# Row sums of the gathered experts brought back through split float32r matmuls instead of float32 ones

A Trainium2 kernel in raw Bass, reviewed for correctness before it was run.

## The reference

~~~python
import math
import jax
import jax.numpy as jnp
from jax import lax
import numpy as np
D_MODEL = 2048
BATCH = 1
SEQ = 256
DEPTH = 1
HEAD_DIM = 128
LRU_BLOCKS = 6
LRU_BD = 128
LRU_W = LRU_BLOCKS * LRU_BD
LRU_C = 8.0
CONV_W = 4
SWA_HEADS = 6
SWA_W = SWA_HEADS * HEAD_DIM
DILATED_PATTERNS = ((128, 1), (512, 4), (2048, 16))
SB_HEADS = 4
SB_W = SB_HEADS * HEAD_DIM
MIX_W = LRU_W + SWA_W + SB_W
IN_W = 2 * LRU_W + 3 * SWA_W + 3 * SB_W
Q_BLOCK = 128
REL_BUCKETS = 32
REL_MAX_DIST = 2048
PEER_HEADS = 8
PEER_NKEYS = 128
PEER_EXPERTS = PEER_NKEYS * PEER_NKEYS
PEER_DQ = 256
PEER_TOPK = 16
TOK_BLOCK = 128
NEG_INF = -1e30
EPS = 1e-6
kernel_name = "hybrid_lru_dilated_stickbreak_peer_block"
def rms_norm(x, g):
    xf = x.astype(jnp.float32)
    y = xf * lax.rsqrt(jnp.mean(xf * xf, axis=-1, keepdims=True) + EPS)
    return (y * g.astype(jnp.float32)).astype(x.dtype)
def t5_bucket(dist):
    dist = np.asarray(dist, np.int32)
    max_exact = REL_BUCKETS // 2
    large = max_exact + (np.log(np.maximum(dist, 1) / max_exact)
                         / np.log(REL_MAX_DIST / max_exact)
                         * (REL_BUCKETS - max_exact)).astype(np.int32)
    large = np.minimum(large, REL_BUCKETS - 1)
    return np.where(dist < max_exact, dist, large).astype(np.int32)
def causal_depthwise_conv(x, w, b):
    C = x.shape[-1]
    y = lax.conv_general_dilated(x, w[:, None, :].astype(x.dtype), window_strides=(1,),
                                 padding=[(CONV_W - 1, 0)],
                                 dimension_numbers=('NWC', 'WIO', 'NWC'),
                                 feature_group_count=C)
    return y + b.astype(x.dtype)
def rg_lru(xa, w_rec, b_rec, w_in, b_in, lam):
    B, S, C = xa.shape
    xf = xa.astype(jnp.float32)
    xb = xf.reshape(B, S, LRU_BLOCKS, LRU_BD)
    r = jax.nn.sigmoid(jnp.einsum('bsnj,njk->bsnk', xb, w_rec.astype(jnp.float32)).reshape(B, S, C)
                       + b_rec.astype(jnp.float32))
    i = jax.nn.sigmoid(jnp.einsum('bsnj,njk->bsnk', xb, w_in.astype(jnp.float32)).reshape(B, S, C)
                       + b_in.astype(jnp.float32))
    log_a = -LRU_C * r * jax.nn.softplus(-lam.astype(jnp.float32))
    a = jnp.exp(log_a)
    u = jnp.sqrt(-jnp.expm1(2.0 * log_a)) * (i * xf)
    def combine(left, right):
        a_l, b_l = left
        a_r, b_r = right
        return a_l * a_r, a_r * b_l + b_r
    _, h = lax.associative_scan(combine, (a, u), axis=1)
    return h.astype(xa.dtype)
def dilated_attention(q, k, v, rel_bias):
    B, S, H, Dh = q.shape
    nb = S // Q_BLOCK
    scale = Dh ** -0.5
    pats = []
    for (w, d) in DILATED_PATTERNS:
        offs = d * np.arange(w // d + 1, dtype=np.int32)
        bias = rel_bias[t5_bucket(offs)].T.astype(jnp.float32)
        pats.append((jnp.asarray(offs), bias))
    def block(bi):
        t0 = bi * Q_BLOCK
        qb = lax.dynamic_slice_in_dim(q, t0, Q_BLOCK, axis=1)
        tpos = t0 + jnp.arange(Q_BLOCK)
        lses, outs = [], []
        for offs, bias in pats:
            pos = tpos[:, None] - offs[None, :]
            valid = pos >= 0
            posc = jnp.maximum(pos, 0)
            kg = jnp.take(k, posc, axis=1)
            vg = jnp.take(v, posc, axis=1)
            logits = jnp.einsum('bqhd,bqkhd->bhqk', qb, kg).astype(jnp.float32) * scale
            logits = logits + bias[None, :, None, :]
            logits = jnp.where(valid[None, None], logits, NEG_INF)
            m = jnp.max(logits, axis=-1, keepdims=True)
            p = jnp.exp(logits - m)
            s = jnp.sum(p, axis=-1, keepdims=True)
            o = jnp.einsum('bhqk,bqkhd->bqhd', (p / s).astype(vg.dtype), vg).astype(jnp.float32)
            lses.append((m + jnp.log(s))[..., 0])
            outs.append(o)
        wts = jax.nn.softmax(jnp.stack(lses, axis=0), axis=0)
        wts = jnp.transpose(wts, (0, 1, 3, 2))[..., None]
        return jnp.sum(wts * jnp.stack(outs, axis=0), axis=0).astype(q.dtype)
    out = lax.map(block, jnp.arange(nb))
    return jnp.transpose(out, (1, 0, 2, 3, 4)).reshape(B, S, H, Dh)
def stick_breaking_attention(q, k, v):
    B, S, H, Dh = q.shape
    nb = S // Q_BLOCK
    scale = Dh ** -0.5
    spos = jnp.arange(S)
    def block(bi):
        t0 = bi * Q_BLOCK
        qb = lax.dynamic_slice_in_dim(q, t0, Q_BLOCK, axis=1)
        z = jnp.einsum('bqhd,bshd->bhqs', qb, k).astype(jnp.float32) * scale
        tpos = t0 + jnp.arange(Q_BLOCK)
        causal = spos[None, :] < tpos[:, None]
        log1m = jnp.where(causal, jax.nn.log_sigmoid(-z), 0.0)
        after = lax.cumsum(log1m, axis=3, reverse=True) - log1m
        A = jnp.where(causal, jnp.exp(jax.nn.log_sigmoid(z) + after), 0.0)
        return jnp.einsum('bhqs,bshd->bqhd', A.astype(v.dtype), v)
    out = lax.map(block, jnp.arange(nb))
    return jnp.transpose(out, (1, 0, 2, 3, 4)).reshape(B, S, H, Dh)
def hybrid_mixer(h, w_in, conv_w, conv_b, w_rec, b_rec, w_gi, b_gi, lam, rel_bias,
                 g_lru, g_swa, g_sb, w_out):
    B, S, _ = h.shape
    z = h @ w_in
    cuts = np.cumsum([LRU_W, LRU_W, SWA_W, SWA_W, SWA_W, SB_W, SB_W]).tolist()
    xa, ga, qb, kb, vb, qc, kc, vc = jnp.split(z, cuts, axis=-1)
    xa = causal_depthwise_conv(xa, conv_w, conv_b)
    ya = rg_lru(xa, w_rec, b_rec, w_gi, b_gi, lam) * jax.nn.gelu(ga)
    hs = lambda t, n: t.reshape(B, S, n, HEAD_DIM)
    yb = dilated_attention(hs(qb, SWA_HEADS), hs(kb, SWA_HEADS), hs(vb, SWA_HEADS),
                           rel_bias).reshape(B, S, SWA_W)
    yc = stick_breaking_attention(hs(qc, SB_HEADS), hs(kc, SB_HEADS),
                                  hs(vc, SB_HEADS)).reshape(B, S, SB_W)
    y = jnp.concatenate([rms_norm(ya, g_lru), rms_norm(yb, g_swa), rms_norm(yc, g_sb)], axis=-1)
    return y @ w_out
def peer_ffn(h, wq, subkeys, u_tab, v_tab):
    B, S, D = h.shape
    T = B * S
    hf = h.reshape(T, D)
    q = (hf @ wq).reshape(T, PEER_HEADS, 2, PEER_DQ // 2)
    s = jnp.einsum('thcd,hckd->thck', q, subkeys).astype(jnp.float32)
    v_top, i_top = lax.top_k(s, PEER_TOPK)
    cand_s = (v_top[:, :, 0, :, None] + v_top[:, :, 1, None, :]).reshape(T, PEER_HEADS, -1)
    cand_i = (i_top[:, :, 0, :, None] * PEER_NKEYS + i_top[:, :, 1, None, :]).reshape(T, PEER_HEADS, -1)
    best_s, best_pos = lax.top_k(cand_s, PEER_TOPK)
    ids = jnp.take_along_axis(cand_i, best_pos, axis=-1)
    g = jax.nn.softmax(best_s, axis=-1)
    nblk = T // TOK_BLOCK
    HK = PEER_HEADS * PEER_TOPK
    def block(args):
        xb, idb, gb = args
        ub = jnp.take(u_tab, idb, axis=0)
        act = jax.nn.gelu(jnp.einsum('tkd,td->tk', ub, xb).astype(jnp.float32))
        vb = jnp.take(v_tab, idb, axis=0)
        return jnp.einsum('tk,tkd->td', (gb * act).astype(xb.dtype), vb)
    y = lax.map(block, (hf.reshape(nblk, TOK_BLOCK, D), ids.reshape(nblk, TOK_BLOCK, HK),
                        g.reshape(nblk, TOK_BLOCK, HK)))
    return y.reshape(B, S, D)
def setup_inputs(seed: int = 0) -> dict:
    key = jax.random.key(seed)
    ks = jax.random.split(key, 24)
    D = D_MODEL
    f32 = jnp.float32
    def nrm(k, shape, s):
        return jax.random.normal(k, shape, f32) * s
    u = jax.random.uniform(ks[13], (DEPTH, LRU_W), f32, minval=0.9, maxval=0.999)
    sig = u ** (1.0 / LRU_C)
    lam = jnp.log(sig) - jnp.log1p(-sig)
    return {
        "x": nrm(ks[0], (BATCH, SEQ, D), 1.0),
        "c": nrm(ks[1], (BATCH, D), 1.0),
        "w_mod": nrm(ks[2], (DEPTH, D, 6 * D), 0.5 * D ** -0.5),
        "b_mod": nrm(ks[3], (DEPTH, 6 * D), 0.02),
        "norm_mix": 1.0 + nrm(ks[4], (DEPTH, D), 0.02),
        "norm_ffn": 1.0 + nrm(ks[5], (DEPTH, D), 0.02),
        "w_in": nrm(ks[6], (DEPTH, D, IN_W), D ** -0.5),
        "conv_w": nrm(ks[7], (DEPTH, CONV_W, LRU_W), CONV_W ** -0.5),
        "conv_b": nrm(ks[8], (DEPTH, LRU_W), 0.02),
        "lru_w_rec": nrm(ks[9], (DEPTH, LRU_BLOCKS, LRU_BD, LRU_BD), LRU_BD ** -0.5),
        "lru_b_rec": nrm(ks[10], (DEPTH, LRU_W), 0.02),
        "lru_w_in": nrm(ks[11], (DEPTH, LRU_BLOCKS, LRU_BD, LRU_BD), LRU_BD ** -0.5),
        "lru_b_in": nrm(ks[12], (DEPTH, LRU_W), 0.02),
        "lru_lambda": lam,
        "rel_bias": nrm(ks[14], (REL_BUCKETS, SWA_HEADS), 0.1),
        "gnorm_lru": 1.0 + nrm(ks[15], (DEPTH, LRU_W), 0.02),
        "gnorm_swa": 1.0 + nrm(ks[16], (DEPTH, SWA_W), 0.02),
        "gnorm_sb": 1.0 + nrm(ks[17], (DEPTH, SB_W), 0.02),
        "w_out": nrm(ks[18], (DEPTH, MIX_W, D), MIX_W ** -0.5),
        "peer_wq": nrm(ks[19], (DEPTH, D, PEER_HEADS * PEER_DQ), D ** -0.5),
        "peer_subkeys": nrm(ks[20], (DEPTH, PEER_HEADS, 2, PEER_NKEYS, PEER_DQ // 2), (PEER_DQ // 2) ** -0.5),
        "peer_u": nrm(ks[21], (DEPTH, PEER_EXPERTS, D), D ** -0.5),
        "peer_v": nrm(ks[22], (DEPTH, PEER_EXPERTS, D), 1.0),
        "final_norm": 1.0 + nrm(ks[23], (D,), 0.02),
    }
def reference(x, c, w_mod, b_mod, norm_mix, norm_ffn, w_in, conv_w, conv_b,
              lru_w_rec, lru_b_rec, lru_w_in, lru_b_in, lru_lambda, rel_bias,
              gnorm_lru, gnorm_swa, gnorm_sb, w_out, peer_wq, peer_subkeys,
              peer_u, peer_v, final_norm):
    cs = jax.nn.silu(c)
    for l in range(DEPTH):
        mod = cs @ w_mod[l] + b_mod[l]
        sh1, sc1, g1, sh2, sc2, g2 = [m[:, None, :] for m in jnp.split(mod, 6, axis=-1)]
        h = rms_norm(x, norm_mix[l]) * (1.0 + sc1) + sh1
        x = x + g1 * hybrid_mixer(h, w_in[l], conv_w[l], conv_b[l], lru_w_rec[l], lru_b_rec[l],
                                  lru_w_in[l], lru_b_in[l], lru_lambda[l], rel_bias,
                                  gnorm_lru[l], gnorm_swa[l], gnorm_sb[l], w_out[l])
        h = rms_norm(x, norm_ffn[l]) * (1.0 + sc2) + sh2
        x = x + g2 * peer_ffn(h, peer_wq[l], peer_subkeys[l], peer_u[l], peer_v[l])
    return rms_norm(x, final_norm)
_drawn_inputs = setup_inputs
def setup_inputs(seed=0):
    import zlib
    import numpy as np
    out = dict(_drawn_inputs(seed))
    spreads = {}
    factors = {'norm_mix': 3.73,
     'conv_b': 2.819,
     'lru_b_rec': 31.574,
     'lru_b_in': 24.613,
     'rel_bias': 3.337,
     'gnorm_lru': 96.27,
     'gnorm_swa': 99.625,
     'gnorm_sb': 124.255,
     'final_norm': 23.201,
     'norm_ffn': 18.718}
    for name, (base, spread) in spreads.items():
        noise = np.random.default_rng([zlib.crc32(name.encode()), seed]).standard_normal(out[name].shape)
        drawn = base * np.exp(spread * noise) if base else spread * noise
        out[name] = jnp.asarray(drawn.astype(out[name].dtype))
    for name, factor in factors.items():
        out[name] = (out[name] * factor).astype(out[name].dtype)
    return out
~~~

## The kernel before

This version passed the check below.

Parts that the change does not touch are left out, as marked.

~~~python
from contextlib import ExitStack
import concourse.bass as bass
import numpy as np
from concourse import mybir
P = 128
F32 = mybir.dt.float32
F32R = mybir.dt.float32r
I32 = mybir.dt.int32
U32 = mybir.dt.uint32
ALU = mybir.AluOpType
ACT = mybir.ActivationFunctionType
AX = mybir.AxisListType
T = 256
TT = T // P
D = 2048
KD = D // P
EPS = 1e-6
LRU_N, SWA_H, SB_H = 6, 6, 4
CONV_W = 4
LRU_C = 8.0
HEAD_SCALE = 128.0 ** -0.5
PATTERNS = ((128, 1), (512, 4), (2048, 16))
BUCKETS, MAX_DIST = 32, 2048
NEG_INF = -1e30
TAKEN = -3.0e38
PEER_H, TOPK = 8, 16
HC = 2 * PEER_H
NB = 128
XA, QC, KC, VC, QB, KB, VB, GA, NZ = 0, 6, 10, 14, 18, 24, 30, 36, 42
N_OUT = NZ
N_WQ = N_OUT + KD
N_U = N_WQ + KD
W_RING = 4
N_SLAB = KD
# ... lines 35 to 38 left out
M_ALL = M_G2 + KD
M_RING0 = 6
M_RING = 4
M_MID = 36
OUT_ORDER = (*range(12, 16), *range(0, 12))
LAST = 3
# ... lines 45 to 47 left out
PICKS = PEER_H * TOPK
REP = 4
SET_T = P // REP
SETS = N1 // SET_T
SET_G = PICKS // REP
TAKES = (("u", 0), ("u", 1), ("v", 0), ("u", 2), ("v", 1), ("v", 2))
N_TAKES = len(TAKES) * SET_G
ACT_RING = 24
EARLY = 20
HELD = 48
BATCH = 8
V_RING = 8
LAST_V = 4
GT = 4
SPREADS = N0 // GT
HOT_RING = 3
S0_TAKES = 36
U_TAKES = (0, 1, 0, 1, 0, 4) + (7, 7, 7, 7, 7, 6, 6, 5, 4, 4)
V_TAKES = N_TAKES - S0_TAKES - sum(U_TAKES)
G2_TAKE = 136
Y_BANKS = tuple(range(2, 8))
assert HELD % BATCH == 0 and NB % BATCH == 0 and N0 % GT == 0
PAR = {}
# ... lines 71 to 76 left out
N_PAR = _at
CST = {"ident": (0, P), "iota": (P, P)}
N_CST = 2 * P
MIX = {"after": (0, P), "strict": (P, T), "bar": (P + T, T), "times": (P + 2 * T, T)}
N_MIX = P + 3 * T
N_SHIFT = T + P
class Steps:
# ... lines 84 to 89 left out
    def settle(self, n=None):
        self.engine.wait_ge(self.sem, self.n if n is None else n)
def hybrid_block(nc, xT, xrow, fnorm, par, cst, mixc, shifts, relb, wmod, wst, lruw, subk, sel, utab, vtab, hrow_dram, rel_dram, res_dram, silu_dram, gain_dram, out):
    ctx = ExitStack()
    with ctx:
        def sem(name):
            return ctx.enter_context(nc.semaphore(name))
        base = (nc.sbuf_base + 31) // 32 * 32
        size = (nc.sbuf_usable_end - base) // 4 - 8
        ctx.enter_context(nc.sbuf_tensor("slab", [P, size], F32))
        def at(name, kb, shape, dt=F32):
            assert kb * 256 + int(np.prod(shape)) <= size, name
            return nc.alloc_sbuf_tensor_at(name, [P, *shape], dt, offset=base + int(kb * 1024))
# ... lines 103 to 171 left out
        assert k <= 157.5
        sel_sb = at("sel_sb", 4.25, [SETS, P])
        gidx_f = at("gidx_f", 5.75, [PICKS])
        gidx = at("gidx", 6.25, [SETS, SET_G], I32)
        gate_rep = at("gate_rep", 6.625, [SETS, SET_G])
        dots = at("dots", 7, [SETS, SET_G])
        pact = at("pact", 7.375, [SETS, SET_G])
        hrow = at("hrow", 189.5, [D])
        hrep = at("hrep", 173.5, [SETS, D])
        yacc = at("yacc", 173.5, [SETS, D])
        act_u = at("act_u", 45.5, [HELD, N0])
        hot_a = at("hot_a", 189.5, [HOT_RING, GT, P])
        hot_b = at("hot_b", 213.5, [HOT_RING, GT, P])
        p0 = at("p0", 77.5, [NB, N0])
        gat = [at(f"gat{i}", kb, [D]) for i, kb in enumerate((197.5, 205.5, 61.5, 69.5))]
        vmore = [at(f"vmore{i}", kb, [D]) for i, kb in enumerate((45.5, 53.5, 157.5, 165.5))]
        csil_back = at("csil_back", 77.5, [D])
        g2_ring = [at(f"g2_ring{i}", 85.5 + 8 * i, [D]) for i in range(G2_RING)]
        ysb = at("ysb", 77.5, [KD, T])
        xf = at("xf", 93.5, [D])
        x2 = at("x2", 101.5, [TT, D])
        g2row = at("g2row", 117.5, [D])
        fnrow = at("fnrow", 125.5, [D])
        diag_g2 = at("diag_g2", 133.5, [KD, P])
        sel_back = at("sel_back", 141.5, [SETS, P])
        def p0_free(kb):
            return -(-int((kb - 77.5) * 256) // N0)
        ps = ctx.enter_context(nc.psum_tensor("ps", [P, 8, 512], F32))
        def banks(b, *shape):
            n = int(np.prod(shape))
            flat = ps[:, b:b + (n + 511) // 512, :].rearrange("p a b -> p (a b)")[:, 0:n]
            names = "abcd"[:len(shape)]
            if len(shape) == 1:
                return flat
            return flat.rearrange(f"p ({' '.join(names)}) -> p {' '.join(names)}",
                                  **{names[i]: shape[i] for i in range(1, len(shape))})
        ps_w = [banks(0, T), banks(1, T)]
        ps_acc = [ps[:, c // 2, (c % 2) * T:(c % 2 + 1) * T] for c in range(N_SLAB)]
        ps_csil = banks(0, KD, P)
        ps_gates = banks(2, 2, LRU_N, T)
        ps_vt = [banks(2, 4, P), banks(3, 4, P), banks(4, 4, P)]
        ps_bz0, ps_bz1 = banks(4, SB_H, T), banks(6, SB_H, P)
        ps_bo = banks(2, SB_H, T)
        ps_l1, ps_l0 = banks(5, SWA_H, T), banks(3, SWA_H, P)
        ps_pt0, ps_pt1 = banks(3, SWA_H, P), banks(5, 2, SWA_H, P)
        ps_so = banks(2, SWA_H, T)
        ps_ssq = [banks(5, 2, T)[:, 0], banks(5, 2, T)[:, 1], banks(6, T)]
        ps_sc = [banks(2 + i, TT, P) for i in range(4)]
        ps_spread = [banks(4 + i, GT, P) for i in range(HOT_RING)]
        ps_y = [ps[:, Y_BANKS[kk // 3], (kk % 3) * N0:(kk % 3 + 1) * N0] for kk in range(KD)]
        ps_u = [ps[:, i, 0:N0] for i in range(2)]
        ps_rep = banks(6, SETS, 2, P)
        row_banks = ((0, 1, 6, 7), (2, 3, 4, 5))
        def act_slot(b):
# ... lines 226 to 264 left out
        def row_of(tensor, slot):
            return tensor[:, slot].rearrange("p k c -> p (k c)")
        def quarter(u):
            return slice(u * 512, (u + 1) * 512)
        def tile_of(tensor, i):
# ... lines 270 to 294 left out
        s_modacc, s_modv, s_acc = sem("mod_tiles_added"), sem("mod_parts"), sem("slab_banks_done")
        s_wmm, s_wev = sem("chunk_products"), sem("chunks_evacuated")
        s_conv, s_gate, s_sig, s_a = sem("conv_done"), sem("gates_in_psum"), sem("sigmoids"), sem("a_and_tanh")
        s_var, s_sqrt, s_gelu = sem("lru_scale_squared"), sem("lru_scale"), sem("gate_branch_done")
        s_vt, s_vev = sem("v_transposed"), sem("v_evacuated")
        s_sl, s_slr, s_sm, s_se, s_sp = (sem("swa_logits"), sem("swa_logits_read"), sem("swa_shifted"),
                                         sem("swa_exp"), sem("swa_probs"))
        s_spt, s_spe, s_so = sem("swa_probs_transposed"), sem("swa_probsT_ready"), sem("swa_out")
        s_bz, s_bzr, s_bln, s_bsp = sem("sb_scores"), sem("sb_scores_read"), sem("sb_log"), sem("sb_softplus")
        s_baf, s_bx, s_bex, s_bp, s_bo = (sem("sb_after"), sem("sb_exponent"), sem("sb_expd"), sem("sb_weights"),
                                          sem("sb_out"))
        s_ya, s_yb, s_yc, s_y = sem("ya_ready"), sem("yb_ready"), sem("yc_ready"), sem("y_normed")
        s_sqk = sem("row_quarters_squared")
        s_sc, s_scr = sem("peer_scores"), sem("peer_scores_read")
        s_gx, s_ge, s_pk, s_pkt, s_pkr = (sem("gate_shifted"), sem("gate_exp"), sem("picks_ready"),
                                          sem("picks_transposed"), sem("picks_read"))
        s_hot, s_gmm, s_gev = sem("one_hots"), sem("gates_spread"), sem("gates_staged")
        s_hps, s_hrow, s_gidx, s_used, s_pact = (sem("h_rows_in_psum"), sem("h_rows"), sem("row_numbers"),
                                                 sem("gathers_used"), sem("row_weights_gelu"))
        s_p0, s_ybank, s_ysb, s_yzero, s_dg2, s_yrow = (sem("weight_batches"), sem("y_banks_done"), sem("y_banks_copied"),
                                                        sem("y_low_columns_zero"), sem("g2_diagonal"), sem("y_rows_in_psum"))
        s_sel, s_selb, s_gidxf, s_rep, s_grep, s_hrowd, s_hrep, s_yg = (
            sem("selection_loaded"), sem("selection_back_loaded"), sem("row_numbers_float"), sem("numbers_spread"),
            sem("gates_by_row"), sem("h_rows_stored"), sem("h_rows_by_set"), sem("row_sums_times_g2"))
        s_xf, s_rstd2, s_o1 = sem("x2_times_norm"), sem("last_rstd"), sem("second_rows_out")
        s_hhi, s_h1 = sem("h_hi_tiles"), sem("h1_tiles")
        s_chi, s_clo = sem("chunk_hi_halves"), sem("chunk_lo_halves")
        s_vmm = sem("v_block_products")
        s_x2, s_o, s_st = sem("x2_quarters"), sem("out_rows"), sem("out_stored")
        block = ctx.enter_context(nc.Block())
        def stretch(engine, n0, n1, body, per=4):
            if n1 - n0 >= 2 * per:
                assert (n1 - n0) % per == 0
                with engine.Fori(0, (n1 - n0) // per) as i:
                    for j in range(per):
                        body((n0 + j) % per, i * per + (n0 + j), i, n0 + j)
            else:
                for n in range(n0, n1):
                    body(n % per, n, 0, n)
        def turns(i, n, ring, per=4):
            return i * (per // ring) + (n // ring + 1)
        @block.sync
        def _(sp):
            sp.dma_start(par_sb[:], par).then_inc(s_par, 16)
            sp.dma_start(cst_sb[:], cst).then_inc(s_cst, 16)
# ... lines 340 to 378 left out
            for m in range(NB):
# ... lines 380 to 384 left out
                else:
                    sp.wait_ge(s_vmm, m - V_RING + 1)
                sp.dma_start(v_slot(m), vnat[:, m, :]).then_inc(s_v[m % V_RING], 16)
            for half in range(2):
# ... lines 389 to 395 left out
        def _(pe):
# ... lines 397 to 402 left out
            def chunk(j, n, i, k, src=hid, between=None, tiles=None, free=None, low=0):
                pe.wait_ge(s_wev, n - 1 if free is None else free)
                pe.wait_ge(s_w[j], turns(i, k, W_RING) * 16)
                for kk in range(KD):
# ... lines 407 to 615 left out
            for b in range(2, EARLY):
                u_chunk((N_U + b) % 4, N_U + b, 0, N_U + b)
                if b == EARLY - 7:
                    pe.wait_ge(s_hrow, 4)
                    turn_picks(0)
                    pe.wait_ge(s_sel, 16)
                    pe.wait_ge(s_gidxf, 1)
                    for s_ in range(SETS):
                        mm(ps_rep[:, s_, 0], sel_sb[:, s_], gidx_f[:], start=True, stop=True, skip_group_check=True)
                        r = mm(ps_rep[:, s_, 1], sel_sb[:, s_], pick_t[:, 0, 2].rearrange("p h k -> p (h k)"),
                               start=True, stop=True, skip_group_check=True)
                    r.then_inc(s_rep, 1)
            turn_picks(1)
            pe.wait_ge(s_gidx, REP)
            pe.wait_ge(s_grep, REP)
            pe.wait_ge(s_pkr, 2)
            def spread(n):
# ... lines 633 to 636 left out
                for t in range(GT):
                    r = mm(ps_spread[r_][:, t, :], hot_a[:, r_, t, :], hot_b[:, r_, t, :], start=True, stop=True)
                r.then_inc(s_gmm, 1)
            for b in range(EARLY, HELD):
                lo, hi = spreads_of(b)
                def between(kk):
                    if kk == KD // 2 - 1:
                        spread(lo)
                    if kk == KD - 1 and hi - lo > 1:
                        spread(lo + 1)
                chunk((N_U + b) % 4, N_U + b, 0, N_U + b, src=h32, low=N1, between=between)
            stretch(pe, N_U + HELD, N_U + NB, u_chunk)
            def v_ready(m):
                pe.wait_ge(s_v[m % V_RING], (m // V_RING + 1) * 16)
                pe.wait_ge(s_p0, m // BATCH + 1)
            def v_tile(m, kk):
                return mm(ps_y[kk], v_slot(m)[:, kk * P:(kk + 1) * P], p0[:, m, :], start=(m == 0 and kk % 3 == 0),
                          stop=(m == NB - 1), skip_group_check=True)
            pe.wait_ge(s_gev, SPREADS)
            for m in range(NB - LAST_V):
                v_ready(m)
                for kk in range(KD):
                    r = v_tile(m, kk)
                r.then_inc(s_vmm, 1)
            def row_sums(u):
                for s_ in range(SETS):
                    pe.wait_ge(s_yg, s_ + 1 if s_ < SETS - 1 else SETS + u)
                    mm(banks(2 * u, 512), sel_back[:, s_], yacc[:, s_, quarter(u)], start=(s_ == 0), stop=False,
                       skip_group_check=True)
            def y_rows(u):
                pe.wait_ge(s_ysb, min(6, (4 * u + 3) // 3 + 1))
                row_sums(u)
                for h in range(TT):
                    for i in range(4):
                        r = mm(ps[:, 2 * u + h, i * P:(i + 1) * P], ysb[:, 4 * u + i, h * P:(h + 1) * P],
                               diag_g2[:, 4 * u + i, :], start=(h > 0), stop=(h > 0 or i == 3), skip_group_check=True)
                    r.then_inc(s_yrow, 1)
            for m in range(NB - LAST_V, NB):
                v_ready(m)
            for j in range(len(Y_BANKS)):
                for m in range(NB - LAST_V, NB):
                    for kk in range(3 * j, min(3 * j + 3, KD)):
                        r = v_tile(m, kk)
                r.then_inc(s_ybank, 1)
                if j == 2:
                    pe.wait_ge(s_dg2, 1)
                    pe.wait_ge(s_yzero, 1)
                    pe.wait_ge(s_selb, 16)
                    pe.wait_ge(s_wev, N_U + NB)
                    y_rows(0)
                if j == 3:
                    y_rows(1)
            y_rows(2)
            y_rows(3)
        @block.scalar
        def _(act):
            A = nc.scalar.activation
            own = Steps(act, s_act)
            act.wait_ge(s_par, 16)
            A(csil, pcol("c"), ACT.Exp, scale=-1.0).then_inc(s_silu_e, 1)
            own.did(A(tiny[0], pcol("lam"), ACT.Abs))
            own.settle()
            A(tiny[1], tiny[0], ACT.Exp, scale=-1.0).then_inc(s_lam, 1)
            for q in range(4):
                act.wait_ge(s_x[q], 16)
                A(squares0[:, 4 * q:4 * q + 4], x0[:, 4 * q:4 * q + 4], ACT.Square).then_inc(s_sq, 1)
            act.wait_ge(s_csps, 1)
            A(csil_row[:], ps_csil.rearrange("p k c -> p (k c)"), ACT.Copy).then_inc(s_csrow, 1)
            def root(n, means):
                act.wait_ge(s_ms, n)
                A(means, means, ACT.Sqrt).then_inc(s_root, 1)
            root(1, ms[:, 0:1, :])
            act.wait_ge(s_relps, 1)
            A(rel_rows[:], ps[:, 0:SWA_H, 0:N_SHIFT], ACT.Copy).then_inc(s_relrow, 1)
            def load_w(slot, n):
                act.dma_start(wraw[:, slot], wst[bass.ds(n, 1)].rearrange("o p k c -> (o p) k c")).then_inc(s_w[slot], 16)
# ... lines 713 to 724 left out
            for n in range(N_SLAB):
                if n < N_SLAB - 2:
                    act.wait_ge(s_acc, n // 2 + 1)
                elif n == N_SLAB - 2:
                    multiplied((N_SLAB - 1) % 4, N_SLAB - 1, 0, N_SLAB - 1)
                A(z[:, n], ps_acc[n], ACT.Copy).then_inc(s_wev, 1)
            def evac(j, n, i, k):
                multiplied(j, n, i, k)
                A(tile_of(z, n if k < GA else n - GA), ps_w[k % 2], ACT.Copy).then_inc(s_wev, 1)
            stretch(act, 16, 18, evac)
            def values(first, m):
                for g in range(m):
                    act.wait_ge(s_vt, first + g + 1)
                    if first == 0:
                        A(vs[:, g, SWA_H:], ps_vt[g], ACT.Copy).then_inc(s_vev, 1)
                    elif g == 0:
                        A(vs[:, 0, 0:4], ps_vt[0], ACT.Copy).then_inc(s_vev, 1)
                    elif g == 1:
                        own.did(A(vs[:, 0, 4:6], ps_vt[1][:, 0:2], ACT.Copy))
                        A(vs[:, 1, 0:2], ps_vt[1][:, 2:4], ACT.Copy).then_inc(s_vev, 1)
                    else:
                        A(vs[:, 1, 2:6], ps_vt[2], ACT.Copy).then_inc(s_vev, 1)
            act.wait_ge(s_reld, 16)
            values(0, 2)
# ... lines 749 to 793 left out
            act.wait_ge(s_y, 1)
            A(y_hi[:, 12:16], yc[:], ACT.Copy).then_inc(s_yhi, 1)
            stretch(act, 40, 41, evac)
            act.wait_ge(s_spt, 1)
            act.wait_ge(s_sl, 2)
            own.did(A(pt0[:, :, 0:P], ps_pt0, ACT.Copy))
            act.wait_ge(s_spt, 2)
            A(pt0[:, :, P:T], ps_pt1[:, 0], ACT.Copy).then_inc(s_spe, 1)
            A(pt1[:], ps_pt1[:, 1], ACT.Copy).then_inc(s_spe, 1)
            def out_hi(s):
                slot = (N_OUT + s) % W_RING
                act.wait_ge(s_w[slot], turns(0, N_OUT + s, W_RING) * 16)
                A(ohi[s % W_RING][:], row_of(wraw, slot), ACT.Copy).then_inc(s_ohi, 1)
            def tile_hi(k_):
                act.wait_ge(s_y, k_ + 2)
                A(y_hi[:, k_], hid[:, k_], ACT.Copy).then_inc(s_yhi, 1)
            out_hi(0)
            stretch(act, 41, 42, evac)
# ... lines 812 to 853 left out
            for kk in range(KD):
                act.wait_ge(s_wev, N_OUT + kk + 1)
                A(h_hi[:, kk, :], h32[:, kk, :], ACT.Copy).then_inc(s_hhi, 1)
            def score_out(hc):
                act.wait_ge(s_sc, hc + 1)
                if hc == 0:
                    act.wait_ge(s_spill, 16)
                A(score[:, :, hc, :], ps_sc[hc % 4], ACT.Copy).then_inc(s_scr, 1)
            def chunk_hi(hc):
                slot = (N_WQ + hc) % W_RING
                act.wait_ge(s_w[slot], turns(0, N_WQ + hc, W_RING) * 16)
                A(chi[:, (hc - 2) % 4], wraw[:, slot], ACT.Copy).then_inc(s_chi, 1)
            chunk_hi(2)
            for hc in range(HC):
                multiplied((N_WQ + hc) % 4, N_WQ + hc, 0, N_WQ + hc)
                if hc >= 4:
                    act.wait_ge(s_sc, hc - 3)
                A(qry[:, hc % 4, :], ps_w[hc % 2], ACT.Copy).then_inc(s_wev, 1)
                if hc:
                    score_out(hc - 1)
                if hc + 3 < HC:
                    chunk_hi(hc + 3)
            def gelu(b):
                if b >= HELD and b % BATCH == 0:
                    act.wait_ge(s_p0, (b - (HELD if b < HELD + ACT_RING else ACT_RING)) // BATCH + 1)
                act.wait_ge(s_wmm, N_U + b + 1)
                A(act_u[:, act_slot(b), :], ps_u[b % 2], ACT.Gelu_apprx_tanh).then_inc(s_wev, 1)
# ... lines 881 to 883 left out
            for b in range(4):
                act.wait_ge(s_hps, b + 1)
                A(hrow[:, quarter(b)], banks(4 + b, 512), ACT.Copy).then_inc(s_hrow, 1)
            def picks_out(tt):
                act.wait_ge(s_pkt, tt + 1)
                A(picks[:, :, tt * P:(tt + 1) * P], ps_spread[tt][:, 0:3], ACT.Copy).then_inc(s_pkr, 1)
            for b in range(2, EARLY):
                gelu(b)
                if b == EARLY - 7:
                    picks_out(0)
                    act.wait_ge(s_rep, 1)
                    for r_ in range(REP):
                        rows = slice(r_ * SET_T, (r_ + 1) * SET_T)
                        A(gate_rep[rows], ps_rep[rows, :, 1, r_ * SET_G:(r_ + 1) * SET_G], ACT.Copy).then_inc(s_grep, 1)
                if b in (8, 15):
                    tt = b // 9
# ... lines 900 to 902 left out
            def gates_out(n):
                act.wait_ge(s_gmm, n + 1)
                A(p0[:, :, n * GT:(n + 1) * GT], ps_spread[n % HOT_RING].rearrange("p t b -> p b t"),
                  ACT.Copy).then_inc(s_gev, 1)
            for b in range(EARLY, HELD):
                lo, hi = spreads_of(b)
# ... lines 909 to 912 left out
            def row_gelu(c):
                act.wait_ge(s_used, (TAKES.index(("u", c)) + 1) * SET_G)
                A(pact[:, c], dots[:, c], ACT.Gelu_apprx_tanh).then_inc(s_pact, 1)
            for b in range(HELD, NB):
                gelu(b)
                if b == HELD + BATCH:
                    row_gelu(0)
                if b == NB - 3 * BATCH:
                    row_gelu(1)
            row_gelu(2)
            own.did(A(unused, ones[:, 0:1], ACT.Sqrt))
            act.wait_ge(s_csd, 16)
            act.wait_ge(s_vmm, p0_free(85.5))
            act.dma_start(csil_back[:], silu_dram.to_broadcast([P, D])).then_inc(s_csb, 16)
            for m in range(KD):
                if m >= G2_RING:
                    act.wait_ge(s_modacc, M_G2 + m - G2_RING + 1)
                else:
                    act.wait_ge(s_vmm, p0_free(93.5 + 8 * m))
                act.dma_start(g2_ring[m % G2_RING][:], wmod[M_G2 + m]).then_inc(s_mg2[m % G2_RING], 16)
                if m == KD - 4:
                    act.wait_ge(s_vmm, p0_free(133.5))
                    act.dma_start(x2[:], res_dram).then_inc(s_back, 16)
                    act.dma_start(fnrow[:], fnorm.to_broadcast([P, D])).then_inc(s_fn, 16)
            act.wait_ge(s_vmm, p0_free(143))
            act.dma_start(sel_back[:], sel[:, 1]).then_inc(s_selb, 16)
            act.wait_ge(s_modv, 4)
            act.dma_start(gain_dram[1:2].rearrange("o (k p) -> p (o k)", p=P), modv[:, 5, :],
                          allow_slow_non_contiguous=True).then_inc(s_g2d, 16)
            act.wait_ge(s_g2d, 16)
            act.dma_start(g2row[:], gain_dram[1:2].to_broadcast([P, D])).then_inc(s_g2, 16)
            def y_out(j):
                n = min(3, KD - 3 * j)
                act.wait_ge(s_ybank, j + 1)
                A(ysb[:, 3 * j:3 * j + n, N1:T], ps[:, Y_BANKS[j], 0:n * N0].rearrange("p (k t) -> p k t", t=N0),
                  ACT.Copy).then_inc(s_ysb, 1)
            def squares_of(u):
                for h in range(TT):
                    square_row(x2[:, h, quarter(u)], row_sum2, s_x2, 2 * u + h, done=4 * TT, col=4 * h + u)
            act.wait_ge(s_yzero, 1)
            for j in range(4):
                y_out(j)
            squares_of(0)
            y_out(4)
            y_out(5)
            for u in range(1, 4):
                squares_of(u)
            root(6, row_mean2)
            act.wait_ge(s_rstd2, 1)
            for u in range(4):
                act.wait_ge(s_xf, u + 1)
                A(xf[:, quarter(u)], xf[:, quarter(u)], ACT.Copy, scale=row_mean2[:, 1:2]).then_inc(s_o1, 1)
        @block.vector
        def _(dve):
            V = nc.vector
# ... lines 968 to 1028 left out
            def h_lower(hi):
                for kk in range(KD):
                    dve.wait_ge(s_hhi, kk + 1)
                    V.tensor_tensor(h_lo[:, kk, :], h32[:, kk, :], hi[:, kk, :].bitcast(F32),
                                    ALU.subtract).then_inc(s_h, 1)
            dve.wait_ge(s_lam, 1)
            e, s_, s2, acc = tiny[1], tiny[2], tiny[3], tiny[4]
# ... lines 1036 to 1090 left out
            for e_, z_, ps_ in ((e0, zs0, ps_bz0), (e1, zs1, ps_bz1)):
                V.tensor_tensor(e_[:], z_[:], ps_, ALU.subtract).then_inc(s_bx, 1)
            for i, (e_, w) in enumerate(((e0, T), (e1, P))):
                dve.wait_ge(s_bex, i + 1)
# ... lines 1095 to 1103 left out
            def swa_shift(i, l, src, width):
# ... lines 1105 to 1110 left out
                V.tensor_tensor(l[:], l[:], top.unsqueeze(2).to_broadcast([P, SWA_H, width]),
                                ALU.subtract).then_inc(s_sm, 1)
            def swa_probs(i, l, width):
                dve.wait_ge(s_se, i + 1)
# ... lines 1115 to 1135 left out
            dve.wait_ge(s_yhi, 1)
            V.tensor_tensor(yc_lo[:], yc[:], y_hi[:, 12:16].bitcast(F32), ALU.subtract).then_inc(s_ylo, 1)
            add_mods(M_G1 + 35, M_G1 + M_MID)
            def out_lo(s):
                slot = (N_OUT + s) % W_RING
                dve.wait_ge(s_ohi, s + 1)
                V.tensor_tensor(row_of(wlo, slot), row_of(wraw, slot), ohi[s % W_RING][:].bitcast(F32),
                                ALU.subtract).then_inc(s_olo, 1)
            out_lo(0)
            out_lo(1)
# ... lines 1146 to 1157 left out
            for kk in range(12):
                dve.wait_ge(s_yhi, kk + 2)
                V.tensor_tensor(y_lo[:, kk, :], hid[:, kk, :], y_hi[:, kk, :].bitcast(F32), ALU.subtract).then_inc(s_ylo, 1)
            for s in range(4, KD):
                out_lo(s)
# ... lines 1163 to 1174 left out
            for q in range(8):
# ... lines 1176 to 1178 left out
                own.settle()
                V.tensor_tensor(x1[:, h, quarter(u)], x1[:, h, quarter(u)], row_tmp[:, u % 2], ALU.add).then_inc(s_x1, 1)
                if q == 4:
                    row_root(row_sum, row_mean, 0, 0)
# ... lines 1183 to 1200 left out
            def chunk_lo(hc):
                slot = (N_WQ + hc) % W_RING
                dve.wait_ge(s_chi, hc - 1)
                V.tensor_tensor(wlo[:, slot], wraw[:, slot], chi[:, (hc - 2) % 4].bitcast(F32),
                                ALU.subtract).then_inc(s_clo, 1)
            chunk_lo(2)
            for hc in range(HC):
# ... lines 1208 to 1218 left out
            for tt in range(TT):
# ... lines 1220 to 1228 left out
                V.tensor_tensor(gate, gate, stat[:, 0:PEER_H].unsqueeze(2).to_broadcast(tri),
                                ALU.subtract).then_inc(s_gx, 1)
                for c in range(2):
                    if c == 0:
# ... lines 1233 to 1240 left out
                if tt == 1:
                    dve.wait_ge(s_grep, REP)
                    for r_ in range(REP):
                        rows = slice(r_ * SET_T, (r_ + 1) * SET_T)
# ... lines 1245 to 1250 left out
                if tt == 0:
                    first, second = (pick_t[:, 0, c].rearrange("p h k -> p (h k)") for c in range(2))
                    V.scalar_tensor_tensor(gidx_f[:], first, float(NB), second, ALU.mult, ALU.add).then_inc(s_gidxf, 1)
            dve.wait_ge(s_pkr, 2)
            own.settle()
# ... lines 1256 to 1266 left out
            def take(g):
                kind, s_, k = taken(g)
                slot, count, _ = gather_slot(g)
                if kind == "u":
                    if k == 0:
                        dve.wait_ge(s_hrep, 64 if s_ < 2 else 128)
                    dve.wait_ge(s_gat[slot], count)
                    V.scalar_tensor_tensor(gat[slot][:], gat[slot][:], 1.0, hrep[:, s_], ALU.mult, ALU.mult,
                                           accum_out=dots[:, s_, k:k + 1]).then_inc(s_used, 1)
                    return
                if k == 0:
                    dve.wait_ge(s_pact, s_ + 1)
                    dve.wait_ge(s_used, g)
                    own.did(V.tensor_tensor(pact[:, s_], pact[:, s_], gate_rep[:, s_], ALU.mult))
                    own.did(V.memset(yacc[:, s_], 0.0)); own.settle()
                dve.wait_ge(s_gat[slot], count)
                if k:
                    dve.wait_ge(s_used, g)
                V.scalar_tensor_tensor(yacc[:, s_], gat[slot][:], pact[:, s_, k:k + 1], yacc[:, s_], ALU.mult,
                                       ALU.add).then_inc(s_used, 1)
            def weights(i):
                dve.wait_ge(s_wev, N_U + (i + 1) * BATCH)
                blocks, held = slice(i * BATCH, (i + 1) * BATCH), act_slot(i * BATCH)
                V.tensor_tensor(p0[:, blocks, :], act_u[:, held:held + BATCH, :], p0[:, blocks, :], ALU.mult).then_inc(s_p0, 1)
            dve.wait_ge(s_hrowd, 16)
            done = 0
            for n in range(SPREADS):
# ... lines 1294 to 1303 left out
            def add_g2(m):
                slot, turn = m % G2_RING, m // G2_RING
                if m == 0:
                    dve.wait_ge(s_csb, 16)
                dve.wait_ge(s_mg2[slot], (turn + 1) * 16)
                V.scalar_tensor_tensor(g2_ring[slot][:], g2_ring[slot][:], 1.0, csil_back[:], ALU.mult, ALU.mult,
                                       accum_out=mod_sum[:, M_G2 + m:M_G2 + m + 1]).then_inc(s_modacc, 1)
            m = 0
            for g in range(done, N_TAKES):
                take(g)
                if g >= G2_TAKE and (g - G2_TAKE) % 3 == 0 and m < KD:
                    add_g2(m)
                    m += 1
                    if m == KD:
                        part_done(5, M_G2)
                        dve.wait_ge(s_modv, 4)
                        dve.wait_ge(s_vmm, p0_free(141.5))
                        V.tensor_tensor(diag_g2[:], ident.unsqueeze(1).to_broadcast([P, KD, P]),
                                        modv[:, 5, :].unsqueeze(2).to_broadcast([P, KD, P]), ALU.mult).then_inc(s_dg2, 1)
                        V.memset(ysb[:, :, 0:N1], 0.0).then_inc(s_yzero, 1)
            dve.wait_ge(s_g2, 16)
            for s_ in range(SETS - 1):
                V.tensor_tensor(yacc[:, s_], yacc[:, s_], g2row[:], ALU.mult).then_inc(s_yg, 1)
            dve.wait_ge(s_used, N_TAKES)
            for u in range(4):
                V.tensor_tensor(yacc[:, SETS - 1, quarter(u)], yacc[:, SETS - 1, quarter(u)], g2row[:, quarter(u)],
                                ALU.mult).then_inc(s_yg, 1)
            dve.wait_ge(s_back, 16)
            dve.wait_ge(s_fn, 16)
            for u in range(4):
                for h in range(TT):
                    dve.wait_ge(s_yrow, 2 * u + h + 1)
                    V.tensor_tensor(x2[:, h, quarter(u)], x2[:, h, quarter(u)], banks(2 * u + h, 512), ALU.add).then_inc(s_x2, 1)
                dve.wait_ge(s_x2, 2 * u + 2)
                V.tensor_tensor(xf[:, quarter(u)], x2[:, 1, quarter(u)], fnrow[:, quarter(u)], ALU.mult).then_inc(s_xf, 1)
            dve.wait_ge(s_sqk, 8 * TT)
            own.did(V.tensor_reduce(row_mean2, row_sum2.rearrange("p (h u) -> p h u", u=4), AX.X, ALU.add)); own.settle()
            V.tensor_scalar(row_mean2, row_mean2, 1.0 / D, EPS, ALU.mult, ALU.add).then_inc(s_ms, 1)
            dve.wait_ge(s_root, 6)
            V.reciprocal(row_mean2, row_mean2).then_inc(s_rstd2, 1)
            dve.wait_ge(s_rstd2, 1)
            for u in range(4):
                V.scalar_tensor_tensor(x2[:, 0, quarter(u)], x2[:, 0, quarter(u)], row_mean2[:, 0:1], fnrow[:, quarter(u)],
                                       ALU.mult, ALU.mult).then_inc(s_o, 1)
        @block.gpsimd
        def _(pool):
            pool.wait_ge(s_relrow, 1)
            pool.wait_ge(s_wmm, N_SLAB - 1)
# ... lines 1352 to 1357 left out
            pool.dma_start(gain_dram[0:1].rearrange("o (k p) -> p (o k)", p=P), modv[:, 2, :],
                           allow_slow_non_contiguous=True).then_inc(s_g1d, 16)
            pool.wait_ge(s_g1d, 16)
            pool.wait_ge(s_ya, 1)
            pool.dma_start(g1row[:], gain_dram[0:1].to_broadcast([P, D])).then_inc(s_g1, 16)
            pool.wait_ge(s_x1, 4 * TT)
            pool.dma_start(sel_sb[:], sel[:, 0]).then_inc(s_sel, 16)
            pool.wait_ge(s_hrow, 4)
            pool.dma_start(hrow_dram, hrow[0:N1]).then_inc(s_hrowd, 16)
            pool.wait_ge(s_hrowd, 16)
            by_set = hrow_dram.rearrange("(s t) d -> t s d", t=SET_T)
            for r_ in range(REP):
                pool.dma_start(hrep[r_ * SET_T:(r_ + 1) * SET_T, 0:2], by_set[:, 0:2]).then_inc(s_hrep, 16)
            pool.wait_ge(s_gidx, REP)
            for g in range(N_TAKES):
                kind, s_, k = taken(g)
                slot, _, held = gather_slot(g)
                if g == S0_TAKES:
                    pool.wait_ge(s_gmm, SPREADS)
                    for r_ in range(REP):
                        pool.dma_start(hrep[r_ * SET_T:(r_ + 1) * SET_T, 2], by_set[:, 2]).then_inc(s_hrep, 16)
                if held is not None:
                    pool.wait_ge(s_used, held + 1)
                elif g >= S0_TAKES:
                    pool.wait_ge(s_p0, HELD // BATCH)
                pool.indirect_dma_start(out=gat[slot][:], out_offset=None, in_=utab if kind == "u" else vtab,
                                        in_offset=bass.IndirectOffsetOnAxis(ap=gidx[:, s_, k:k + 1], axis=0)).then_inc(s_gat[slot], 16)
def t5_bucket(dist):
    exact = BUCKETS // 2
# ... lines 1387 to 1413 left out
def kernel(x, c, w_mod, b_mod, norm_mix, norm_ffn, w_in, conv_w, conv_b, lru_w_rec, lru_b_rec, lru_w_in, lru_b_in,
# ... lines 1415 to 1418 left out
    A = np.asarray
# ... lines 1420 to 1454 left out
    aps = {k: nc.dram_tensor(k, v.shape, mybir.dt.from_np(v.dtype), kind="ExternalInput").ap() for k, v in arrays.items()}
    hrow = nc.dram_tensor("hrow_dram", (N1, D), F32, kind="Internal").ap()
    rel = nc.dram_tensor("rel_dram", (SWA_H, P * N_SHIFT), F32, kind="Internal").ap()
    kept = nc.dram_tensor("x1_dram", (P, TT, D), F32, kind="Internal").ap()
    silu = nc.dram_tensor("silu_dram", (1, D), F32, kind="Internal").ap()
    gain = nc.dram_tensor("gain_dram", (2, D), F32, kind="Internal").ap()
    out = nc.dram_tensor("out", (P, TT, D), F32, kind="ExternalOutput").ap()
# ... lines 1462 to 1466 left out
~~~

## The change

The last step for the gathered rows multiplies each set's partial sums by a 0/1 selection matrix, to bring four partial rows together on each token's partition. The change runs these products in float32r. ScalarE rounds each scaled sum into a high part, VectorE subtracts to leave a low part in place of the original, and TensorE adds both parts through a rounded copy of the selection matrix. The high parts reuse gather slots that are idle by then, and the rounded selection takes a freed piece of `p0`.

~~~diff
--- before.py
+++ after.py
@@ -193,8 +193,11 @@
         g2row = at("g2row", 117.5, [D])
         fnrow = at("fnrow", 125.5, [D])
         diag_g2 = at("diag_g2", 133.5, [KD, P])
         sel_back = at("sel_back", 141.5, [SETS, P])
+        sel_r = at("sel_r", 143, [SETS, P], F32R)
+        sums_hi = [at(f"sums_hi{i}", kb, [D], F32R) for i, kb in enumerate((197.5, 205.5, 61.5))]
+        sums_lo = at("sums_lo", 173.5, [SETS, D], F32R)
         def p0_free(kb):
             return -(-int((kb - 77.5) * 256) // N0)
         ps = ctx.enter_context(nc.psum_tensor("ps", [P, 8, 512], F32))
         def banks(b, *shape):
@@ -312,11 +315,12 @@
         s_hps, s_hrow, s_gidx, s_used, s_pact = (sem("h_rows_in_psum"), sem("h_rows"), sem("row_numbers"),
                                                  sem("gathers_used"), sem("row_weights_gelu"))
         s_p0, s_ybank, s_ysb, s_yzero, s_dg2, s_yrow = (sem("weight_batches"), sem("y_banks_done"), sem("y_banks_copied"),
                                                         sem("y_low_columns_zero"), sem("g2_diagonal"), sem("y_rows_in_psum"))
-        s_sel, s_selb, s_gidxf, s_rep, s_grep, s_hrowd, s_hrep, s_yg = (
+        s_sel, s_selb, s_gidxf, s_rep, s_grep, s_hrowd, s_hrep, s_yg, s_yghi, s_selr = (
             sem("selection_loaded"), sem("selection_back_loaded"), sem("row_numbers_float"), sem("numbers_spread"),
-            sem("gates_by_row"), sem("h_rows_stored"), sem("h_rows_by_set"), sem("row_sums_times_g2"))
+            sem("gates_by_row"), sem("h_rows_stored"), sem("h_rows_by_set"), sem("row_sums_times_g2"), sem("row_sums_hi"),
+            sem("selection_rounded"))
         s_xf, s_rstd2, s_o1 = sem("x2_times_norm"), sem("last_rstd"), sem("second_rows_out")
         s_hhi, s_h1 = sem("h_hi_tiles"), sem("h1_tiles")
         s_chi, s_clo = sem("chunk_hi_halves"), sem("chunk_lo_halves")
         s_vmm = sem("v_block_products")
@@ -659,10 +663,12 @@
                     r = v_tile(m, kk)
                 r.then_inc(s_vmm, 1)
             def row_sums(u):
                 for s_ in range(SETS):
-                    pe.wait_ge(s_yg, s_ + 1 if s_ < SETS - 1 else SETS + u)
-                    mm(banks(2 * u, 512), sel_back[:, s_], yacc[:, s_, quarter(u)], start=(s_ == 0), stop=False,
+                    pe.wait_ge(s_yg, SETS + s_ + 1)
+                    mm(banks(2 * u, 512), sel_r[:, s_], sums_hi[s_][:, quarter(u)], start=(s_ == 0), stop=False,
+                       skip_group_check=True)
+                    mm(banks(2 * u, 512), sel_r[:, s_], sums_lo[:, s_, quarter(u)], start=False, stop=False,
                        skip_group_check=True)
             def y_rows(u):
                 pe.wait_ge(s_ysb, min(6, (4 * u + 3) // 3 + 1))
                 row_sums(u)
@@ -680,9 +686,9 @@
                 r.then_inc(s_ybank, 1)
                 if j == 2:
                     pe.wait_ge(s_dg2, 1)
                     pe.wait_ge(s_yzero, 1)
-                    pe.wait_ge(s_selb, 16)
+                    pe.wait_ge(s_selr, 1)
                     pe.wait_ge(s_wev, N_U + NB)
                     y_rows(0)
                 if j == 3:
                     y_rows(1)
@@ -933,15 +939,20 @@
                 if m == KD - 4:
                     act.wait_ge(s_vmm, p0_free(133.5))
                     act.dma_start(x2[:], res_dram).then_inc(s_back, 16)
                     act.dma_start(fnrow[:], fnorm.to_broadcast([P, D])).then_inc(s_fn, 16)
-            act.wait_ge(s_vmm, p0_free(143))
+            act.wait_ge(s_vmm, p0_free(144.5))
             act.dma_start(sel_back[:], sel[:, 1]).then_inc(s_selb, 16)
             act.wait_ge(s_modv, 4)
             act.dma_start(gain_dram[1:2].rearrange("o (k p) -> p (o k)", p=P), modv[:, 5, :],
                           allow_slow_non_contiguous=True).then_inc(s_g2d, 16)
             act.wait_ge(s_g2d, 16)
             act.dma_start(g2row[:], gain_dram[1:2].to_broadcast([P, D])).then_inc(s_g2, 16)
+            act.wait_ge(s_selb, 16)
+            A(sel_r[:], sel_back[:], ACT.Copy).then_inc(s_selr, 1)
+            for s_ in range(SETS):
+                act.wait_ge(s_yg, s_ + 1)
+                A(sums_hi[s_][:], yacc[:, s_], ACT.Copy).then_inc(s_yghi, 1)
             def y_out(j):
                 n = min(3, KD - 3 * j)
                 act.wait_ge(s_ybank, j + 1)
                 A(ysb[:, 3 * j:3 * j + n, N1:T], ps[:, Y_BANKS[j], 0:n * N0].rearrange("p (k t) -> p k t", t=N0),
@@ -1321,14 +1332,14 @@
                         V.tensor_tensor(diag_g2[:], ident.unsqueeze(1).to_broadcast([P, KD, P]),
                                         modv[:, 5, :].unsqueeze(2).to_broadcast([P, KD, P]), ALU.mult).then_inc(s_dg2, 1)
                         V.memset(ysb[:, :, 0:N1], 0.0).then_inc(s_yzero, 1)
             dve.wait_ge(s_g2, 16)
-            for s_ in range(SETS - 1):
+            dve.wait_ge(s_used, N_TAKES)
+            for s_ in range(SETS):
                 V.tensor_tensor(yacc[:, s_], yacc[:, s_], g2row[:], ALU.mult).then_inc(s_yg, 1)
-            dve.wait_ge(s_used, N_TAKES)
-            for u in range(4):
-                V.tensor_tensor(yacc[:, SETS - 1, quarter(u)], yacc[:, SETS - 1, quarter(u)], g2row[:, quarter(u)],
-                                ALU.mult).then_inc(s_yg, 1)
+            for s_ in range(SETS):
+                dve.wait_ge(s_yghi, s_ + 1)
+                V.tensor_tensor(sums_lo[:, s_], yacc[:, s_], sums_hi[s_][:].bitcast(F32), ALU.subtract).then_inc(s_yg, 1)
             dve.wait_ge(s_back, 16)
             dve.wait_ge(s_fn, 16)
             for u in range(4):
                 for h in range(TT):
~~~

## The check

The check is the build for the chip, then a run in the instruction-level simulator with its race detector on. The run must end, and the outputs must be finite and agree with the reference within bounds. The ways it can end:

A. it passes
B. a data race: two accesses to the same memory (SBUF, PSUM or DRAM) that nothing orders, a PSUM bank conflict among them
C. a semaphore race: a wait that different increments can meet, or an increment or clear that is not ordered with a wait and can change what the wait sees
D. deadlock or hang: instructions wait on each other for ever, whether the build finds the cycle, the simulator stops, or the run times out
E. NaN or inf turns up in an output or on the way
F. wrong values: finite, but they differ from the reference by more than the check allows
G. a read of memory that was never written or still holds another tile's data, or an access out of bounds
H. the build refuses the kernel: no space, an operand or instruction that the hardware rules do not allow, or a check of the builder such as low-precision accumulation
I. the chip stops the program with an error

## The review, before the run

Sizes: `ps_rep = banks(6, SETS, 2, P)` and the arithmetic on `SETS`, `N0` and `N1` fit SETS = 3, N1 = 96, N0 = 160. So `p0` covers 77.5 to 157.5 KB.

**sel_r.** It occupies 143 to 144.5 KB, directly after `sel_back` (141.5 to 143), inside `p0`. ScalarE first waits `act.wait_ge(s_vmm, p0_free(144.5))`. That is ceil(67·256/160) = 108, and `s_vmm` reaches NB − LAST_V = 124, so the wait can be met and covers the whole tile. The copy waits `s_selb` ≥ 16, and TensorE waits `s_selr` ≥ 1 before `y_rows(0)`. Safe.

**sums_hi.** The three tiles lie at 197.5, 205.5 and 61.5 KB, exactly `gat[0..2]`. Every gather's completion is awaited by its own `take`. VectorE then waits `dve.wait_ge(s_used, N_TAKES)`, now placed before the first scaling, and only then can `s_yg` rise. ScalarE's write waits `s_yg` ≥ s_+1, so no gather or take is still using these slots. `vmore1` ends at 61.5, and the 24-block ring of `act_u` ends at 60.5. No overlap.

**sums_lo over yacc.** The subtract writes the same bytes as its first input, element for element, in one instruction. ScalarE's read of `yacc[:, s_]` is finished because VectorE waits `s_yghi` ≥ s_+1. That same wait orders VectorE's own earlier scaling, since ScalarE had waited for its increment. Nobody else reads `yacc` afterwards.

**Counts on s_yg.** Three scalings give 1 to 3 and three subtracts give 4 to 6, all from VectorE in program order. TensorE waits SETS + s_ + 1 = 4, 5, 6, again for each u. ScalarE waits 1 to 3. `s_yghi` rises to 3 against waits of 1 to 3. TensorE gets the order on `sums_hi` through VectorE's wait on `s_yghi`.

**Deadlock.** ScalarE now waits for every take before the first `y_out`. VectorE's path to the scalings needs `s_g2` (its DMA is issued earlier on ScalarE), gathers, `s_pact`, and `s_vmm` ≥ 103 for `diag_g2`. TensorE reaches 124 blocks without needing `y_out`. It stops at j == 2 for `s_ysb` ≥ 2, which ScalarE supplies once `s_yg` is 3. The subtracts need only ScalarE. No cycle; the cost is only delay.

**PSUM.** The first high product alone has start=True and covers all 512 columns of bank 2u. The other five sum products and the h = 0 diagonal products accumulate onto written columns. M = 128 and N = 512 fit one bank. Mixing float32r and float32 matmuls in one accumulation changes nothing in the flags, and `skip_group_check=True` stays set.

**Dtypes.** Both operands of every new matmul are F32R and each is written by an instruction with an F32R output. The `.bitcast(F32)` subtract is the form already used for `h_lo` and `y_lo`. Shapes agree: [P, SETS, P] for the selection, [P, D] for each set.

**Numerics.** A 0/1 selection is unchanged by rounding. The high part plus a rounded residual keeps nearly all of float32, far from a visible error.

**Initialisation.** All of `sel_r`, `sums_hi` and `sums_lo` is written before use. Two more semaphores are unlikely to exhaust the 256 on the core, of which some are reserved.

**Least trust.** `square_row` has a left-out body and presumably writes its squares to a scratch tile. `squares_of(0)` may run while TensorE still needs `sums_hi` for u = 1 to 3. The old version required that scratch to avoid `yacc`, but not the idle gather slots. If the scratch lies at 197.5 to 213.5 or 61.5 to 69.5 KB, this is a race. Nothing visible places it there, and it also had to fit the earlier x1 phase. The second open point is a builder rule on mixed float32r and float32 groups.

Chances: A 0.82, B 0.07, C 0.01, D 0.02, E 0.01, F 0.02, G 0.01, H 0.03, I 0.01.

Forecast: A.

## The result

The version passed the check. It also gave the right result on a Trainium2 chip.

## Which parts matter

Each of these was run through the same check:

- the change without its part at lines 663 to 664 (from `pe.wait_ge(s_yg, s_ + 1 if s_ < SETS - 1 else SETS + u)`) of the kernel before: read memory that it had not written, or went out of bounds ("RuntimeError: Attempt to read data for sbuf tensor yacc_135 (id: 93) accessed memory that's potentially conflicting with /   - sums_lo_162 (line 102, ")
- the change without its part at lines 944 to 1330 (from `def y_out(j):`) of the kernel before: deadlocked ("DeadlockException: Deadlock detected! / simulate(): machine quiescent with 18 timeline(s) still parked — deadlock: /   core 0 I-10170: parked on SemWait { wait: SyncWait { sync_type: semaphore, id: 96, ant_name: Some("barrier_Pool_Activation_PE_DVE_SP_gather"), wait_mode: sem_ge_imm, wait_value: Some(4), wait_reg: None }, receive_overhead_ns: 8 }")

## Why

The riskiest choice is `sums_lo` on the bytes of `yacc`, both `at(..., 173.5, [SETS, D])`. For each set, VectorE scales `yacc[:, s_]`, ScalarE copies it to `sums_hi[s_]`, and VectorE then subtracts in place. ScalarE waits `s_yg` ≥ s_ + 1. VectorE waits `dve.wait_ge(s_yghi, s_ + 1)`, so ScalarE's read of that set is over before its bytes change. TensorE no longer reads `yacc`.

The first left-out run bears on that last point. With the old `row_sums` restored, TensorE again reads `yacc` under the old waits, which are 1, 2 and 3 + u. The other parts still add 3 + 3 = 6 to `s_yg`, so every old wait can be met. The run stopped on a read of `yacc_135` "potentially conflicting with" `sums_lo_162`. The total of `s_yg` was also 2 + 4 = 6 in the kernel before; what changed is what each value means. That run restored waits and operands together, so it does not test the new wait `SETS + s_ + 1` alone.

That wait asks for 4, 5 and 6. VectorE reaches them only by the three subtracts, and each follows the matching `s_yghi`. So one semaphore orders TensorE behind both halves. A wait left at `s_ + 1` would be met by the scaling alone and would not order the read of `sums_lo` (not run).

`sums_hi` lies on `gat[0]` to `gat[2]`. N_TAKES is 6 × 32 = 192. `dve.wait_ge(s_used, N_TAKES)` now stands before the first scaling, so `s_yg` cannot rise, and ScalarE cannot write these slots, while a take still reads one. In its old place it stood after two scalings.

`sel_r` spans 143 to 144.5 KB, still inside `p0`. `p0_free(144.5)` is ceil(67 · 256 / 160) = 108 finished blocks, and the tile touches blocks 104 to 107. The old `p0_free(143)` gives 105 and would leave blocks 105 to 107 unordered (not run).

On progress: in ScalarE's program the copies stand before `y_out`. In TensorE's program `pe.wait_ge(s_selr, 1)` stands in the j == 2 branch, ahead of `y_rows(0)`. ScalarE's copies need the scalings, and those need every take. VectorE's stretch there asks TensorE for `s_vmm` ≥ 103, and TensorE reaches 124 before that branch. So the chain has no cycle.

The second left-out run took away the range 944 to 1330, which holds ScalarE's new lines and VectorE's rewrite. The only increment of `s_selr` went with it, while TensorE's wait stayed. By the code, TensorE parks there, ScalarE then lacks `s_ybank` ≥ 4 in `y_out(3)`, and VectorE lacks `s_yrow`. The one waiter printed is a barrier of all five engines, by the code most likely the closing one; the cause is a missing increment, not a cycle.

Among the products that `y_rows` adds into bank 2u, only the high product of set 0 has `start=True`; the h = 1 diagonal products, which also set it, go to bank 2u + 1. The Trainium skill's "PSUM — Partial Sum Buffer" says such a matmul clears the bits of its bank and overwrites. Copying `start=(s_ == 0)` to the low product would have discarded set 0's high part (not run).

Numerically, a selection of zeros and ones survives rounding, and the low half carries what the high half drops, up to its own rounding to float32r. The check and the chip both accepted the result. The remaining error was not printed, nor was any time.

## On a chip

The version also gave the right result on a Trainium2 chip, so for that run the chip agrees with the simulator's pass. Nothing shown says how much error the split products leave or whether the change is faster.

## The review in hindsight

The forecast was right. What decided it was the count on `s_yg`: "Three scalings give 1 to 3 and three subtracts give 4 to 6", set against TensorE's 4, 5, 6. With it went the remark that nobody else reads `yacc` afterwards. The first left-out run breaks exactly that remark, and fails.

The doubt about the scratch of `square_row` was fair, since its body is left out; the pass closes it for this kernel.

One small flaw is in how that doubt was lettered. The review called a possible overlap of two tiles "a race" and gave B 0.07 against G 0.01. The first left-out run shows that reading bytes which another tile has since written can be refused as an ownership conflict before any race is reported. An overlap under two tile names therefore deserved more weight on G.

## What to carry to other kernels

When a new tile is laid over an old one, find every reader of the old name. Restoring a single old reader here was enough for the simulator to refuse the read, although every semaphore wait could be met. When a change keeps a semaphore's total but alters what its values stand for, recount each wait by meaning and not by reachability alone. When a wait is added on a new semaphore, find its increment on the other engine; in a deadlock report, the first waiter printed may be only the closing barrier.
